# A change to a kernel

A Trainium2 kernel in Tile. Each change is traced through the code before it is run; then its result is given, and at the end why.

## The inputs

From the reference program:

~~~python
D_MODEL = 1024
BATCH = 1
SEQ = 1024
DEPTH = 1
DEC_BATCH = 8
DEC_SEQ = 8
PAST_LEN = 8192
PAGE_SIZE = 128
N_HEADS_A = 4
HEAD_K = 128
HEAD_V = 128
QK_W = N_HEADS_A * HEAD_K
WIDTH_A = N_HEADS_A * HEAD_V
QKV_W = 2 * QK_W + WIDTH_A
CONV_W = 4
CHUNK = 64
POOL_WINDOWS = (2, 4, 8, 16)
N_POOL_GROUPS = 4
POOL_GROUP = 128
WIDTH_B = N_POOL_GROUPS * POOL_GROUP
POOL_HIST = 15
D_FF = 4 * D_MODEL
EPS = 1e-6
IN_SPLITS = (QK_W, QK_W, WIDTH_A, WIDTH_A, N_HEADS_A, N_HEADS_A, WIDTH_B, D_MODEL, D_MODEL)
IN_W = 2 * QK_W + 2 * WIDTH_A + 2 * N_HEADS_A + WIDTH_B + 2 * D_MODEL
kernel_name = 'hybrid_gdn_pool_decoder_step'
_drawn_inputs = setup_inputs
def setup_inputs(seed: int = 0) -> dict:
    key = jax.random.key(seed)
    ks = jax.random.split(key, 24)
    f32 = jnp.float32
    def nrm(k, shape, scale):
        return jax.random.normal(k, shape, f32) * scale
    dt = jnp.exp(jax.random.uniform(ks[8], (DEPTH, N_HEADS_A), f32, math.log(1e-3), math.log(1e-1)))
    return {
        'x_prompt': nrm(ks[0], (BATCH, SEQ, D_MODEL), 1.0),
        'x_sample': nrm(ks[1], (DEC_BATCH, DEC_SEQ, D_MODEL), 1.0),
        'state_conv': nrm(ks[2], (DEPTH, DEC_BATCH, CONV_W - 1, QKV_W), 1.0),
        'state_pool': nrm(ks[3], (DEPTH, DEC_BATCH, POOL_HIST, WIDTH_B), 1.0),
        'state_ssm': nrm(ks[4], (DEPTH, DEC_BATCH, N_HEADS_A, HEAD_K, HEAD_V), 0.5),
        'w_in': nrm(ks[5], (DEPTH, D_MODEL, IN_W), D_MODEL ** -0.5),
        'w_conv': nrm(ks[6], (DEPTH, CONV_W, QKV_W), CONV_W ** -0.5),
        'a_log': jnp.log(jax.random.uniform(ks[7], (DEPTH, N_HEADS_A), f32, 1.0, 16.0)),
        'dt_bias': dt + jnp.log(-jnp.expm1(-dt)),
        'w_onorm': 1.0 + nrm(ks[9], (DEPTH, HEAD_V), 0.02),
        'w_pool_mix': nrm(ks[10], (DEPTH, N_POOL_GROUPS, POOL_GROUP, POOL_GROUP), POOL_GROUP ** -0.5),
        'pool_scale': 1.0 + nrm(ks[11], (DEPTH, WIDTH_B), 0.02),
        'w_a_out': nrm(ks[12], (DEPTH, WIDTH_A, D_MODEL), WIDTH_A ** -0.5),
        'w_b_out': nrm(ks[13], (DEPTH, WIDTH_B, D_MODEL), WIDTH_B ** -0.5),
        'w_o': nrm(ks[14], (DEPTH, D_MODEL, D_MODEL), D_MODEL ** -0.5),
        'g_attn': 1.0 + nrm(ks[15], (DEPTH, D_MODEL), 0.02),
        'g_mlp': 1.0 + nrm(ks[16], (DEPTH, D_MODEL), 0.02),
        'w_up': nrm(ks[17], (DEPTH, D_MODEL, D_FF), D_MODEL ** -0.5),
        'w_down': nrm(ks[18], (DEPTH, D_FF, D_MODEL), D_FF ** -0.5),
        'g_final': 1.0 + nrm(ks[19], (D_MODEL,), 0.02),
    }
def setup_inputs(seed=0):
    import zlib
    import numpy as np
    out = dict(_drawn_inputs(seed))
    spreads = {}
    factors = {'w_onorm': 8.0, 'pool_scale': 6.136, 'g_mlp': 3.396, 'g_final': 2.846}
    for name, (base, spread) in spreads.items():
        noise = np.random.default_rng([zlib.crc32(name.encode()), seed]).standard_normal(out[name].shape)
        drawn = base * np.exp(spread * noise) if base else spread * noise
        out[name] = jnp.asarray(drawn.astype(out[name].dtype))
    for name, factor in factors.items():
        out[name] = (out[name] * factor).astype(out[name].dtype)
    return out
~~~

## The kernel

This version passes the check below. Parts that the changes do not touch are left out, as marked.

~~~python
# ... lines 1 to 4 stand in the diff
import concourse.tile as tile
from concourse import mybir
F32 = mybir.dt.float32
F32R = mybir.dt.float32r
BF16 = mybir.dt.bfloat16
I32 = mybir.dt.int32
AF = mybir.ActivationFunctionType
ALU = mybir.AluOpType
PSUM = bass.MemoryType.PSUM
DRAM = bass.MemoryType.DRAM
P = 128
D = 1024
KD = D // P
NT = 1088
# ... lines 19 to 23 left out
EPS = 1e-6
WINS = (2, 4, 8, 16)
HIST = 15
CT, CB = 544, 272
G, ORDER = 8, (0, 3, 2, 1, 4, 5, 6)
# ... lines 29 to 34 left out
C_CNT = 1160
C_W = 1186
C_ID = C_W
def constants():
# ... lines 39 to 53 left out
    at = C_CNT
    for w in WINS:
        c[:, at:at + w - 1] = 1.0 / np.arange(1, w, dtype=np.float32)[None, :]
        at += w - 1
    return c
class Builder:
# ... lines 60 to 62 left out
    def name(self, s):
        self.n += 1
        return f"{s}_{self.n}"
    def tr(self, out, in_, k=P):
        self.nc.tensor.transpose(out=out, in_=in_, identity=self.ident[0:k, 0:k])
    def rsqrt(self, x, cols):
        v = self.nc.vector
        y = self.sm.tile([P, cols], F32, name=self.name("rs"), tag=f"rs{cols}", bufs=4)
        t = self.sm.tile([P, cols], F32, name=self.name("rt"), tag=f"rt{cols}", bufs=2)
        v.tensor_scalar(out=y.bitcast(I32), in0=x.bitcast(I32), scalar1=-0.5, scalar2=MAGIC,
                        op0=ALU.mult, op1=ALU.add)
        for _ in range(3):
            v.tensor_mul(t, y, y)
            v.scalar_tensor_tensor(out=t, in0=t, scalar=-0.5, in1=x, op0=ALU.mult, op1=ALU.mult)
            v.scalar_tensor_tensor(out=y, in0=t, scalar=1.5, in1=y, op0=ALU.add, op1=ALU.mult)
        return y
    def rsqrt1(self, y, s, scale, eps):
        v = self.nc.vector
        x, z, t = (self.sm.tile([P, 1], F32, name=self.name("r1"), tag=f"r1{i}", bufs=3)[0:s.shape[0], :] for i in range(3))
        v.tensor_scalar(out=x, in0=s, scalar1=scale, scalar2=eps, op0=ALU.mult, op1=ALU.add)
        v.tensor_scalar(out=y.bitcast(I32), in0=x.bitcast(I32), scalar1=-0.5, scalar2=MAGIC,
                        op0=ALU.mult, op1=ALU.add)
        v.tensor_scalar(out=z, in0=x, scalar1=-0.5, scalar2=None, op0=ALU.mult)
        for _ in range(3):
            v.scalar_tensor_tensor(out=t, in0=y, scalar=z, in1=y, op0=ALU.mult, op1=ALU.mult)
            v.scalar_tensor_tensor(out=y, in0=t, scalar=1.5, in1=y, op0=ALU.add, op1=ALU.mult)
# ... lines 89 to 97 left out
    def weights(self, src, kb, hi=None, lo=None, raw=None, pool=None, early=False):
# ... lines 99 to 101 left out
        if pool:
            hi, lo = self.big(F32R), self.big(F32R)
        elif hi is None:
            hi, lo = self.wtile("wh"), self.wtile("wl")
        hi, lo = hi[:, 0:D], lo[:, 0:D]
# ... lines 107 to 112 left out
    def wtile(self, tag):
# ... lines 114 to 116 left out
        return self.wp.tile([P, D], F32R, name=self.name(tag), tag=tag, bufs=2)
    def mm3(self, ps, wh, wl, xh, xl, first, last):
        mm = self.nc.tensor.matmul
        mm(ps, lhsT=wh, rhs=xh, start=first, stop=False)
        mm(ps, lhsT=wh, rhs=xl, start=False, stop=False)
        mm(ps, lhsT=wl, rhs=xh, start=False, stop=last)
# ... lines 123 to 128 left out
    def gemm_steps(self, w, sub, x, tb, nk=KD):
        n = TBS[tb][1]
        ps = self.psmm()
        c = slice(sub * P, (sub + 1) * P)
# ... lines 133 to 139 left out
    def drain(self, steps):
        while True:
            try:
                next(steps)
            except StopIteration as e:
                return e.value
    def pump(self, pe, side=0):
        for q, ns in ((self.side, side), (self.bulk, pe)):
# ... lines 148 to 155 left out
    def finish_until(self, q, name):
        while any(n == name for n, _ in q):
# ... lines 158 to 162 left out
    def build(self):
        tc, nc = self.tc, self.nc
        with ExitStack() as ctx, ExitStack() as ctx2:
            self.cp = ctx.enter_context(tc.tile_pool(name="cp", bufs=1))
            self.sm = ctx.enter_context(tc.tile_pool(name="sm", bufs=1))
            self.wp = ctx.enter_context(tc.tile_pool(name="wp", bufs=1))
            self.st = ctx.enter_context(tc.tile_pool(name="st", bufs=1))
            self.dp = ctx.enter_context(tc.tile_pool(name="dp", bufs=1, space=DRAM))
            ctxp = ctx.enter_context(ExitStack())
            self.pm = ctxp.enter_context(tc.tile_pool(name="pm", bufs=1, space=PSUM))
            ctxh = ctx.enter_context(ExitStack())
            self.cq = ctxh.enter_context(tc.tile_pool(name="cq", bufs=1))
            self.hp = ctxh.enter_context(tc.tile_pool(name="hp", bufs=1))
            self.xT_d = self.dp.tile([KD, P, NT], F32, name="xT_d")
            self.x1_d = self.dp.tile([KD, P, NT], F32, name="x1_d")
            self.F_d = self.dp.tile([16, 7, P, CT], F32, name="F_d")
            self.on_d = self.dp.tile([H, P, NT], F32, name="on_d")
            self.ta_d = self.dp.tile([KD, P, NT], F32, name="ta_d")
            self.tb_d = self.dp.tile([KD, P, NT], F32, name="tb_d")
            self.tz_d = self.dp.tile([H, P, NT], F32, name="tz_d")
# ... lines 183 to 187 left out
            self.bulk, self.side, self.due = deque(), deque(), {}
            rp = ctx2.enter_context(tc.tile_pool(name="rp", bufs=1, reuse_waits="tile"))
            self.rp = rp
            with tc.tile_pool(name="p0", bufs=1, reuse_waits="tile") as self.p0:
                self.start()
            with tc.tile_pool(name="g", bufs=1, reuse_waits="tile") as self.g:
                cuts = (0,) + (2, 5, 9, 18)
                for h in range(H):
                    self.bulk.extend(("gate", self.gate(*f)) for f in fills[cuts[h]:cuts[h + 1]])
                    if h < H - 1:
                        self.bulk.append((h + 1, self.head(h + 1)))
# ... lines 199 to 203 left out
                for h in range(H):
                    self.finish_until(self.bulk, h)
                    self.finish_until(self.side, (h, 1))
                    qkv = self.qkv
                    self.pump(500, 0)
                    prep = self.prepare(h, qkv)
                    self.chain(h, *qkv[0:2], prep)
                while self.bulk or self.side:
# ... lines 212 to 241 stand in the diff
        nc, a = self.nc, self.a
        warm = self.p0.tile([P, 1], F32, name="warm")
        nc.vector.memset(warm, 0.0)
        nc.scalar.activation(out=warm, in_=warm, func=AF.Exp)
        self.xt, raws = [], []
# ... lines 247 to 250 left out
        for t in range(NCH):
            rows = P if t < 8 else 64
            x = self.p0.tile([P, D], F32, name=self.name("x"), tag="x", bufs=9)
            src = a["x_prompt"][0, t * P:(t + 1) * P, :] if t < 8 else a["x_sample"].rearrange("b t d -> (b t) d")
            nc.sync.dma_start(out=x[0:rows, :], in_=src)
            self.xt.append(x)
            for i in {2: (0, 1, 2)}.get(t, ()):
                raw = self.p0.tile([P, D], F32, name=self.name("raw"), tag="raw", bufs=3)
                nc.sync.dma_start(out=raw.rearrange("p (k c) -> p k c", k=KD),
                                  in_=self.w_in(i * 512).rearrange("(k p) c -> p k c", p=P))
                raws.append(raw)
        ps = self.psch()
        self.tr(ps[:, 0:8], vec[0:8, :], 8)
# ... lines 264 to 266 left out
        self.ss = self.sm.tile([P, NCH], F32, name="ss1")
        extra = [self.wp.tile([P, D], F32R, name=f"w{i}", tag="wr", bufs=2) for i in range(2)]
        self.first = [self.weights(None, KD, raw=raws[0], early=True), self.weights(None, KD, raw=raws[1], early=True),
                      self.weights(None, KD, raw=raws[2], hi=extra[0], lo=extra[1], early=True)]
        self.stats = [self.stats1(0)]
        self.norm1(0)
        self.bulk.append((0, self.head0(0)))
        for tb in range(1, 3):
            self.norm1(tb)
            self.finish_until(self.bulk, 0)
            self.bulk.append((0, self.head0(tb)))
        self.setup()
        self.finish_until(self.bulk, 0)
    def setup(self):
# ... lines 281 to 283 left out
        vec = self.p0.tile([P, D], F32, name="vecb", tag="x", bufs=9)[:, 0:P]
# ... lines 285 to 288 left out
        ps = self.psch()
        self.tr(ps[:, 0:61], vec[0:61, :], 61)
# ... lines 291 to 299 left out
        sc = [self.p0.tile([P, D], F32, name=f"sc{i}", tag="x", bufs=9) for i in range(2)]
# ... lines 301 to 303 left out
        sp = self.p0.tile([P, D], F32, name="sp", tag="x", bufs=9)[:, 0:512]
        nc.sync.dma_start(out=sp[0:120, :], in_=a["state_pool"].rearrange("o b t c -> (o b t) c"))
        self.scT = self.cq.tile([P, 12, 24], F32, name="scT")
        ps = self.psch()
        for m in range(12):
            self.tr(ps[:, m * 24:(m + 1) * 24], sc[m // 6][0:24, m % 6 * P:(m % 6 + 1) * P], 24)
        nc.vector.tensor_copy(self.scT.rearrange("p m t -> p (m t)"), ps[:, 0:288])
        self.spT = self.cq.tile([P, 4, 120], F32, name="spT")
        ps = self.psch()
        for m in range(4):
            self.tr(ps[:, m * 120:(m + 1) * 120], sp[0:120, m * P:(m + 1) * P], 120)
        nc.vector.tensor_copy(self.spT.rearrange("p m t -> p (m t)"), ps[:, 0:480])
        zero = self.p0.tile([P, D], F32, name="zero", tag="x", bufs=9)[:, 0:512]
# ... lines 317 to 323 left out
    def stats1(self, tb):
        nc, ss = self.nc, self.ss
        n = TBS[tb][1]
        tiles = self.tiles1(tb)
        rstd = self.sm.tile([P, 3], F32, name=self.name("rstd"), tag="rs3", bufs=4)
        for j, (t, rows) in enumerate(tiles):
            junk = self.p0.tile([P, D], BF16, name=self.name("junk"), tag="junk", bufs=1)
            nc.scalar.activation(out=junk[0:rows, :], in_=self.xt[t][0:rows, :], func=AF.Square,
                                 accum_out=ss[0:rows, t:t + 1])
            self.rsqrt1(rstd[0:rows, j:j + 1], ss[0:rows, t:t + 1], 1.0 / D, EPS)
        psr = self.psch()
        for j, (t, rows) in enumerate(tiles):
            self.tr(psr[:, j * P:j * P + rows], rstd[0:rows, j:j + 1].broadcast_to([rows, P]), rows)
        rbc = self.p0.tile([P, 384], F32, name=self.name("rbc"), tag="rbc", bufs=2)
        nc.scalar.copy(out=rbc[:, 0:n], in_=psr[:, 0:n])
        return rbc
    def norm1(self, tb):
        nc = self.nc
        t0, n = TBS[tb]
        tiles = self.tiles1(tb)
        hi = self.hp.tile([P, KD, n], F32R, name=self.name("hi"), tag=f"hi{tb}", bufs=1)
        lo = self.hp.tile([P, KD, n], F32R, name=self.name("lo"), tag=f"lo{tb}", bufs=1)
        self.act.append((hi, lo))
        rbc = self.stats[tb]
        for k in range(KD):
# ... lines 349 to 357 left out
            if k % 4 == 0:
                xs = self.p0.tile([P, 4, 384], F32, name=self.name("xs"), tag="xs", bufs=2)
# ... lines 360 to 369 left out
    def gates(self):
        nc, a, v = self.nc, self.a, self.nc.vector
        A = self.g.tile([P, 512], F32, name="ga_", tag="o", bufs=2)
        B = self.g.tile([P, 512], F32, name="gb_", tag="o", bufs=2)
# ... lines 374 to 378 left out
        nc.scalar.copy(out=w[:, :, 0:8], in_=raw)
# ... lines 380 to 388 left out
        ps = self.pstr()
        for c in range(NCH):
            rows = P if c < 8 else 64
# ... lines 392 to 429 left out
        ps = self.psch()
# ... lines 431 to 443 left out
        ps = self.psch()
# ... lines 445 to 451 left out
        ps = self.psch()
# ... lines 453 to 457 left out
    def projected(self, m, tag, w):
        R = self.rp.tile([P, 1115], F32, name=self.name("R"), tag=tag, bufs=2)
# ... lines 460 to 463 left out
    def keep(self, state, tb, ps):
        nc = self.nc
        _, R, Rs = state
# ... lines 467 to 533 left out
    def prepare(self, h, qkv):
# ... lines 535 to 538 left out
        rows = lambda t, w: t[0:P * 512].rearrange("(p c) -> p c", c=512)[:, 0:w]
# ... lines 540 to 573 left out
        for _ in zip(*grow):
            self.pump(600, 600)
        return out
    def gt(self, tag, nb, bufs=2):
# ... lines 578 to 583 left out
        ps = self.pstr()
# ... lines 585 to 589 left out
    def products(self, h, qT, kT, c0, nb):
# ... lines 591 to 597 left out
        sq = self.sm.tile([P, 2, nb], F32, name=self.name("sqk"), tag=f"sqk{nb}", bufs=2)
# ... lines 599 to 606 left out
        def squares(src, which):
# ... lines 608 to 610 left out
            for i in range(nb):
                junk = g.tile([P, P], BF16, name=self.name("jk"), tag="jk", bufs=1)
# ... lines 613 to 615 left out
        ps = squares(kT, 1)
# ... lines 617 to 640 left out
    def grow(self, N, T, U):
# ... lines 642 to 648 left out
        Z = self.gt("Z", nb)
        ps = self.pstr()
# ... lines 651 to 655 left out
        ps = self.pstr()
# ... lines 657 to 661 left out
        Z = self.gt("Z", nb)
        ps = self.pstr()
# ... lines 664 to 670 left out
        ps = self.pstr()
# ... lines 672 to 682 left out
        Z = self.gt("Z", nb)
        ps = self.pstr()
# ... lines 685 to 687 left out
        nc.scalar.copy(out=Z[64:P, 0:256], in_=ps[64:P, 0:256])
        yield
        ps = self.pstr()
# ... lines 691 to 695 left out
    def chain(self, h, qT, kT, prep):
# ... lines 697 to 701 left out
        S = None
        for r in prep[0:2]:
            c0, nb, kd, vs, qk, U, br2, rq = (r[k] for k in ("c0", "nb", "kd", "vs", "qk", "U", "br2", "rq"))
            o = g.tile([P, 512], F32, name=self.name("o"), tag="o", bufs=2)
            for i in range(nb):
# ... lines 707 to 734 left out
                S = Sn
# ... lines 736 to 746 left out
    def small(self, tag, bufs=2):
# ... lines 748 to 760 left out
        ps = self.pstr()
# ... lines 762 to 802 left out
    def normed(self, h, c0, nb, o, rq):
        nc, v, g = self.nc, self.nc.vector, self.g
        so = self.sm.tile([P, nb], F32, name=self.name("so"), tag=f"so{nb}", bufs=2)
        for i in range(nb):
            junk = g.tile([P, P], BF16, name=self.name("jo"), tag="jo", bufs=1)
# ... lines 808 to 817 left out
        ps = self.pstr()
# ... lines 819 to 848 left out
    def pool_branch(self):
# ... lines 850 to 861 left out
        for gi, win in reversed(list(enumerate(WINS))):
            cnt = C_CNT + sum(WINS[:gi]) - gi
            w = self.weights(self.w_in(2056 + gi * P), KD)
            A, B = self.big(), self.big()
# ... lines 866 to 869 left out
            for tb, (t0, n) in enumerate(TBS):
                ps = self.gemm(w, 0, self.hT, tb)
                np_ = min(n, NP - t0)
                nc.scalar.copy(out=A[:, HIST + t0:HIST + t0 + np_], in_=ps[:, 0:np_])
                if np_ < n:
                    nc.scalar.copy(out=As[:, :, HIST:23], in_=ps[:, np_:n].rearrange("p (b t) -> p b t", t=8))
                tick()
            nc.gpsimd.tensor_copy(pt[:, gi, 0:15], A[:, NP:NP + 15])
            nc.gpsimd.tensor_copy(pt[:, gi, 15:79].rearrange("p (b t) -> p b t", t=8), As[:, :, HIST:23])
            L = HIST + NP
            src, srcs, step = A, As, 1
            other, others = B, Bs
            Cc = self.big() if win > 2 else None
            Cs = self.mx.tile([P, 8, 23], F32, name=self.name("Cs"), tag="As", bufs=4) if win > 2 else None
            while step < win:
                lo = 2 * step - 1
                v.tensor_tensor(out=other[:, lo:L], in0=src[:, lo:L], in1=src[:, lo - step:L - step], op=ALU.add)
                v.tensor_tensor(out=others[:, :, lo:23], in0=srcs[:, :, lo:23], in1=srcs[:, :, lo - step:23 - step],
                                op=ALU.add)
                if src is A:
                    src, srcs, other, others = other, others, Cc, Cs
                else:
                    src, srcs, other, others = other, others, src, srcs
                step *= 2
            pl = self.big()
            v.scalar_tensor_tensor(out=pl[:, win - 1:NP], in0=src[:, HIST + win - 1:L], scalar=1.0 / win,
                                   in1=A[:, HIST + win - 1:L], op0=ALU.mult, op1=ALU.subtract)
            v.tensor_tensor(out=pl[:, 0:win - 1], in0=src[:, HIST:HIST + win - 1], in1=C[:, cnt:cnt + win - 1],
                            op=ALU.mult)
            v.tensor_tensor(out=pl[:, 0:win - 1], in0=pl[:, 0:win - 1], in1=A[:, HIST:HIST + win - 1],
                            op=ALU.subtract)
            v.scalar_tensor_tensor(out=pl[:, NP:NT].rearrange("p (b t) -> p b t", t=8), in0=srcs[:, :, HIST:23],
                                   scalar=1.0 / win, in1=As[:, :, HIST:23], op0=ALU.mult, op1=ALU.subtract)
            pend.append((ticks + 3, self.pool_mix(gi, wm, pl)))
# ... lines 904 to 906 left out
        for f in self.rest:
            for i, _ in enumerate(f):
# ... lines 909 to 912 left out
        t = self.big()
        ps = self.psch()
        for gi in range(4):
            self.tr(ps[0:79, gi * P:(gi + 1) * P], pt[:, gi, :])
# ... lines 917 to 920 left out
    def pool_mix(self, gi, wm, pl):
        nc, v = self.nc, self.nc.vector
        hi, lo = self.big(F32R), self.big(F32R)
        for tb, (t0, n) in enumerate(TBS):
            ps = self.psch()
            nc.tensor.matmul(ps[:, 0:n], lhsT=wm[:, gi * P:(gi + 1) * P], rhs=pl[:, t0:t0 + n], start=True, stop=True)
            nc.scalar.activation(out=hi[:, t0:t0 + n], in_=ps[:, 0:n], func=AF.Copy, scale=self.p_scale(gi))
            v.scalar_tensor_tensor(out=lo[:, t0:t0 + n], in0=ps[:, 0:n], scalar=self.p_scale(gi),
                                   in1=hi[:, t0:t0 + n].bitcast(F32), op0=ALU.mult, op1=ALU.subtract)
            if tb < 2:
                yield True
        self.ob[gi] = hi, lo
    def sub(self, tiles):
        return lambda k, tb: tuple(t[:, TBS[tb][0]:TBS[tb][0] + TBS[tb][1]] for t in tiles[k])
    def split(self, hi, lo, f, eng=None):
        self.nc.scalar.copy(out=hi, in_=f)
        (eng or self.nc.vector).tensor_tensor(out=lo, in0=f, in1=hi.bitcast(F32), op=ALU.subtract)
    def gate_z(self, h):
# ... lines 939 to 941 left out
        hi, lo = self.big(F32R), self.big(F32R)
        for tb, (t0, n) in enumerate(TBS):
            on, t = self.tmp(), self.tmp()
            nc.gpsimd.dma_start(out=on[:, 0:n], in_=self.on_d[h, :, t0:t0 + n])
            nc.gpsimd.dma_start(out=t[:, 0:n], in_=self.tz_d[h, :, t0:t0 + n])
            v.tensor_tensor(out=on[:, 0:n], in0=on[:, 0:n], in1=t[:, 0:n], op=ALU.mult)
            self.split(hi[:, t0:t0 + n], lo[:, t0:t0 + n], on[:, 0:n])
# ... lines 949 to 956 stand in the diff
                u = []
                for i, (x, d) in enumerate(((self.oa, self.ta_d), (self.ob, self.tb_d))):
                    wk = [t[:, 4 * i:4 * i + 4, :] for t in w]
                    t = self.tmp()
                    nc.sync.dma_start(out=t[:, 0:n], in_=d[m, :, t0:t0 + n])
                    ps = self.gemm(wk, 0, self.sub(x), tb, 4)
                    v.scalar_tensor_tensor(out=t[:, 0:n], in0=t[:, 0:n], scalar=1.0, in1=ps, op0=ALU.add, op1=ALU.mult)
                    u.append(t)
                v.tensor_tensor(out=u[0][:, 0:n], in0=u[0][:, 0:n], in1=u[1][:, 0:n], op=ALU.add)
                for c in range(2):
                    lo, hi = max(t0, c * CT), min(t0 + n, (c + 1) * CT)
                    if lo < hi:
# ... lines 969 to 974 stand in the diff
        self.npp = getattr(self, "npp", -1) + 1
        return self.pp(("b1", "b2", "b1", "b3")[self.npp % 4])
    def halves(self, t):
# ... lines 978 to 985 stand in the diff
        cols = slice(c * CT, (c + 1) * CT)
        for i in range(KD):
            kt, j = i // 2, i % 2
            m = kt + 4 * j
            w = self.weights(self.a["w_o"][0, :, m * P:(m + 1) * P], KD)
            x = self.tmp()
            nc.sync.dma_start(out=x, in_=self.xT_d[m, :, cols])
            ps = self.ppn()
            for b in range(2):
                for k in range(KD):
                    xh, xl = (t[:, k % 2, b * CB:(b + 1) * CB] for t in self.mg[c][k // 2])
                    self.mm3(ps[:, b, 0:CB], w[0][:, k, :], w[1][:, k, :], xh, xl, k == 0, k == KD - 1)
            if c == 1 and i in (1, 4):
                self.norm2(0, self.acc0, i == 4)
            v.scalar_tensor_tensor(out=self.halves(x), in0=ps[:, :, 0:CB], scalar=0.5, in1=self.halves(x),
                                   op0=ALU.mult, op1=ALU.add)
            nc.gpsimd.dma_start(out=self.x1_d[m, :, cols], in_=x)
            if j == 0:
                F = self.fp.tile([P, 7, CB], F32, name=self.name("F"), tag="F", bufs=1)
            nc.scalar.activation(out=F[:, 2 * j:2 * j + 2, :], in_=self.halves(x), func=AF.Copy, scale=self.g_mlp(m))
            if i == 0:
                nc.scalar.activation(out=acc, in_=x, func=AF.Square)
            else:
                t = self.tmp()
                nc.scalar.activation(out=t, in_=x, func=AF.Square)
                nc.gpsimd.tensor_tensor(out=acc, in0=acc, in1=t, op=ALU.add)
# ... lines 1012 to 1017 stand in the diff
                sub(4, 1, 0)
                sub(5, 3, 4)
                sub(1, 3, 1)
                sub(6, 2, 5)
                for q, s in enumerate((0, 2, 5, 4, 1, 3, 6)):
                    self.split(ops[q][0][:, kt, :], ops[q][1][:, kt, :], F[:, s, :])
        if c == 0:
            self.acc0 = acc
        else:
            self.acc1 = acc
    def norm2(self, c, acc, second):
        nc, v = self.nc, self.nc.vector
        cuts = [(b, j, min(P, CB - j * P)) for b in range(2) for j in range(3)]
# ... lines 1031 to 1037 stand in the diff
            for n, (b, j, rows) in enumerate(cuts):
                v.tensor_scalar(out=ss[0:rows, n:n + 1], in0=ps[0:rows, n:n + 1], scalar1=1.0 / D, scalar2=EPS,
# ... lines 1040 to 1046 stand in the diff
    def a_raw(self, i):
        if not hasattr(self, "raws"):
            self.raws, self.aops, self.ss_ = {}, {}, {}
        if i < 16 and i not in self.raws:
            tag = ("wr", "wl")[i % 2]
            self.raws[i] = [self.wp.tile([P, 4, 256], F32, name=self.name("raw"), tag=tag, bufs=2) for _ in range(2)]
            for j, t in enumerate(self.raws[i]):
                self.nc.sync.dma_start(out=t, in_=self.a["w_up"][0, j * 512:(j + 1) * 512, i * 256:(i + 1) * 256]
                                       .rearrange("(k p) c -> p k c", p=P))
    def a_op(self, i, q):
        if i >= 16:
            return
        nc, v = self.nc, self.nc.vector
        half = lambda t, n: t[:, :, n * P:(n + 1) * P]
        r0, r1 = self.raws[i]
        a11, a21, a12, a22 = half(r0, 0), half(r0, 1), half(r1, 0), half(r1, 1)
        if q == 2:
            self.ss_[i] = self.fp.tile([P, 3, 512], F32, name=self.name("S"), tag="F", bufs=1)
        S = [self.ss_[i][:, n, :].rearrange("p (k c) -> p k c", k=4) for n in range(3)] if q >= 2 else None
        if q == 2:
            v.tensor_tensor(out=S[0], in0=a21, in1=a22, op=ALU.add)
            v.tensor_tensor(out=S[1], in0=S[0], in1=a11, op=ALU.subtract)
        elif q == 4:
            v.tensor_tensor(out=S[2], in0=a11, in1=a21, op=ALU.subtract)
# ... lines 1071 to 1077 stand in the diff
    def product(self, i, q, ps, c, first):
        ah, al = self.aops[i, q]
        bh, bl = self.B[c][q]
        mm, out = self.nc.tensor.matmul, ps[:, c, 0:CB]
        for k in range(4):
# ... lines 1083 to 1085 left out
    def up_pair(self, i, cs, side):
        nc, v = self.nc, self.nc.vector
        sl = slice(cs[0], cs[-1] + 1)
        at = lambda t: self.halves(t)[:, sl, :]
        b1, b2, b3 = (self.pp(t) for t in ("b1", "b2", "b3"))
        c1, c16, c5, c167, h21 = (None,) * 5
        def run(q, ps, first):
            for c in cs:
                self.product(i, q, ps, c, first)
        def copied(ps, t=None):
            t = self.tmp() if t is None else t
            nc.scalar.copy(out=at(t), in_=ps[:, sl, 0:CB])
            return t
        def done(src, t, row, n):
            rb = self.rb.rearrange("p (c n t) -> p n c t", c=2, n=2)[:, n, sl, :]
            v.scalar_tensor_tensor(out=at(t), in0=src, scalar=0.0, in1=rb, op0=ALU.max, op1=ALU.mult)
            nc.scalar.activation(out=at(t), in_=at(t), func=AF.Square)
            if (row, n) != (0, 1):
                keep(t, (0, 1, 5)[row + n])
        def keep(t, q):
            nc.sync.dma_start(out=self.F_d[i, q].rearrange("p (c t) -> p c t", c=2)[:, sl, :], in_=at(t))
        def less(o, a, b, q):
            nc.gpsimd.tensor_tensor(out=at(o), in0=at(a), in1=at(b), op=ALU.subtract)
            keep(o, q)
# ... lines 1110 to 1167 stand in the diff
                if g and n == 0:
# ... lines 1169 to 1199 stand in the diff
            _, _, f, args = self.ev.pop(0)
# ... lines 1201 to 1209 stand in the diff
        for j in range(2):
            src = self.a["w_down"][0, g * 512:(g + 1) * 512, pp * 512:(pp + 1) * 512]
            self.nc.sync.dma_start(out=r[j].rearrange("p (k c) -> p k c", k=2),
                                   in_=src.rearrange("(k j p) c -> j p k c", j=2, p=P)[j])
        self.raws[g, pp, "d"] = [[t.rearrange("p (n i c) -> p i n c", i=2, c=P)[:, i] for t in r] for i in range(2)]
    def da_sum(self, g, pp, q):
        po = self.nc.gpsimd
        (a11, a12), (a21, a22) = self.raws[g, pp, "d"]
        if (g, pp) not in self.ss_:
            if (g, pp) == (0, 0):
                t = self.fp.tile([P, 3, 512], F32, name=self.name("S"), tag="F", bufs=1)
                S = [t[:, n, :] for n in (0, 1, 2, 1)]
            else:
                t, u = (self.wp.tile([P, D], F32, name=self.name("S"), tag="wh", bufs=2) for _ in range(2))
                S = [z[:, n * 512:(n + 1) * 512] for z in (t, u) for n in range(2)]
            self.ss_[g, pp] = [s.rearrange("p (n c) -> p n c", c=P) for s in S]
        S = self.ss_[g, pp]
        if q == 3:
            po.tensor_tensor(out=S[0], in0=a21, in1=a22, op=ALU.add)
        elif q == 2:
            po.tensor_tensor(out=S[1], in0=S[0], in1=a11, op=ALU.subtract)
        elif q == 4:
            po.tensor_tensor(out=S[2], in0=a11, in1=a21, op=ALU.subtract)
        elif q == 5:
            po.tensor_tensor(out=S[3], in0=a12, in1=S[1], op=ALU.subtract)
# ... lines 1235 to 1253 stand in the diff
        xv = lambda i, n: self.xs[pp, i, c][:, :, n * CB:(n + 1) * CB]
        def run(q, ps, first):
            for j, g in enumerate(gs):
                ah, al = self.aops[g, pp, q]
                bh, bl = (t.rearrange("p (k t) -> p k t", k=2) for t in self.bops[g, c, q])
                for p in range(2):
                    for k in range(2):
                        for n, (l, r) in enumerate(((ah, bh), (ah, bl), (al, bh))):
                            nc.tensor.matmul(ps[:, p, 0:CB], lhsT=l[:, k, p, :], rhs=r[:, k, :],
                                             start=first and j + k + n == 0,
                                             stop=j == len(gs) - 1 and k == 1 and n == 2, skip_group_check=not first)
        def copied(ps):
            t = self.halves(self.tmp())
            nc.scalar.copy(out=t, in_=ps[:, :, 0:CB])
# ... lines 1268 to 1297 stand in the diff
            def side():
                self.t += len(gs)
                self.events(self.t)
                if todo:
# ... lines 1302 to 1341 stand in the diff
            nc.sync.dma_start(out=self.o["y_prompt"][0, t0:t0 + n, :], in_=y[0:n, :])
        if n < rows:
            nc.sync.dma_start(out=self.o["y_sample"].rearrange("b t d -> (b t) d")[t0 + n - NP:t0 + rows - NP, :],
                              in_=y[n:rows, :])
_INS = ["x_prompt", "x_sample", "state_conv", "state_pool", "state_ssm", "w_in", "w_conv", "a_log", "dt_bias",
# ... lines 1347 to 1351 left out
def kernel(**inputs):
    import concourse.bacc as bacc
    from concourse.bass_utils import run_bass_kernel_spmd
# ... lines 1355 to 1363 left out
    return tuple(r.results[0][f"out_{n}_dram"] for n, _ in _OUTS)
~~~

## The check

Each version is built for the chip and then run in the instruction-level simulator with its race detector on. The run must end, and the outputs must be finite and agree with the reference within bounds. A version can fail by a data race, a semaphore race, a deadlock, NaN or inf, wrong values, a read of memory that it has not written, or a refusal by the build. The simulator fills memory that was never written with NaN and refuses most reads of bytes that still belong to an earlier tile. Tile gives a tile its slot at its first write; tiles of one tag take their slots in the order in which the code first writes them, while other ready work may be reordered; a deadlock over slots is found when the kernel is built.

## Change 1, to the kernel above

~~~diff
--- before.py
+++ after.py
@@ -1,4 +1,5 @@
 from collections import deque
+from heapq import heappop, heappush
 from contextlib import ExitStack
 import numpy as np
 import concourse.bass as bass
@@ -212,30 +213,31 @@
                     self.pump(1e4, 1e4)
                 self.rest = [self.gate(*f) for f in fills[cuts[H]:]]
             ctx2.close()
-            right = lambda nm: ctx.enter_context(tc.tile_pool(name=nm, bufs=1, side="right", reuse_waits="tile"))
-            self.X = right("X")
+            right = lambda nm, to: to.enter_context(tc.tile_pool(name=nm, bufs=1, side="right", reuse_waits="tile"))
+            ctxx = ExitStack()
+            self.X = right("X", ctxx)
             with tc.tile_pool(name="mx", bufs=1, side="right", reuse_waits="tile") as self.mx:
                 self.pool_branch()
                 ctxh.close()
-                self.Ya = ctx.enter_context(tc.tile_pool(name="Ya", bufs=1, reuse_waits="tile"))
-                self.Yb = ctx.enter_context(tc.tile_pool(name="Yb", bufs=1, reuse_waits="tile"))
+                self.Y = ctx.enter_context(tc.tile_pool(name="Y", bufs=1, reuse_waits="tile"))
                 self.outs()
             del self.mx
             ctxp.close()
+            ctxx.close()
+            self.X = right("Z", ctx)
+            self.places = ([(-300, ("Y", n)) for n in (16, 17)] + [(-290, ("X", n)) for n in range(18)]
+                           + [(-270 + n // 8, ("Y", n)) for n in range(16)])
             with tc.tile_pool(name="pu", bufs=1, space=PSUM, reuse_waits="tile") as self.pu:
-                self.fp = right("fp")
+                self.fp = right("fp", ctx)
                 self.rb = self.fp.tile([P, NT], F32, name="rb")
                 self.B = []
                 self.project(0)
                 self.project(1)
-                self.up_all()
-                self.down_all()
+                with tc.manual_schedule():
+                    self.up_all()
+                    self.down_all()
     def big(self, dt=F32):
         return self.X.tile([P, NT], dt, name=self.name("big"), tag="big", bufs=18)
-    def bigy(self, dt=F32, b=False):
-        if b:
-            return self.Yb.tile([P, NT], dt, name=self.name("bigyb"), tag="bigyb", bufs=8)
-        return self.Ya.tile([P, NT], dt, name=self.name("bigy"), tag="bigy", bufs=10)
     def tmp(self):
         return self.st.tile([P, 544], F32, name=self.name("tmp"), tag="tmp", bufs=5)
     def start(self):
@@ -949,8 +951,8 @@
         self.oa.append((hi, lo))
     def outs(self):
         nc, v = self.nc, self.nc.vector
-        self.mg = [[tuple(self.bigy(F32R, not c).rearrange("p (m t) -> p m t", m=2) for _ in range(2)) for _ in range(4)]
-                   for c in range(2)]
+        y = [self.place(("Y", n), F32R).rearrange("p (m t) -> p m t", m=2) for n in range(16)]
+        self.mg = [[(y[8 * c + 2 * k], y[8 * c + 2 * k + 1]) for k in range(4)] for c in range(2)]
         for m in range(KD):
             w = self.weights([self.a[k][0, :, m * P:(m + 1) * P] for k in ("w_a_out", "w_b_out")], KD)
             for tb, (t0, n) in enumerate(TBS):
@@ -969,6 +971,13 @@
                         g = self.mg[c][m // 2]
                         at = slice(lo - c * CT, hi - c * CT)
                         self.split(g[0][:, m % 2, at], g[1][:, m % 2, at], u[0][:, lo - t0:hi - t0])
+    def place(self, at, dt):
+        pool, n = at
+        return {"X": self.X, "Y": self.Y}[pool].tile([P, NT], dt, name=self.name("z"), tag=f"z{n}", bufs=1)
+    def slot(self, until, dt=F32R):
+        at = heappop(self.places)[1]
+        heappush(self.places, (until, at))
+        return self.place(at, dt)
     def pp(self, tag="b1"):
         return self.pu.tile([P, 2, 512], F32, name=self.name("pp"), tag=tag, bufs={"b1": 2}.get(tag, 1))
     def ppn(self):
@@ -978,8 +987,7 @@
         return t.rearrange("p (b t) -> p b t", b=2)
     def project(self, c):
         nc, v = self.nc, self.nc.vector
-        home = lambda q: self.big(F32R) if c == 0 or q < 2 else self.bigy(F32R, q < 6)
-        ops = [tuple(home(q).rearrange("p (k t) -> p k t", k=4) for _ in range(2)) for q in range(7)]
+        ops = [tuple(self.slot(2 * q - 12).rearrange("p (k t) -> p k t", k=4) for _ in range(2)) for q in range(7)]
         self.B.append(ops)
         home = (self.fp, "tq") if c == 0 else (self.st, "acc")
         acc = home[0].tile([P, CT], F32, name=self.name("acc"), tag=home[1], bufs=1)
@@ -1012,6 +1020,7 @@
             if j == 1:
                 if i == KD - 1 and c == 1:
                     self.a_raw(0)
+                    self.a_raw(1)
                     self.a_op(0, 0)
                     self.a_op(0, 1)
                 sub = lambda o, a, b: v.tensor_tensor(out=F[:, o, :], in0=F[:, a, :], in1=F[:, b, :], op=ALU.subtract)
@@ -1031,7 +1040,7 @@
         if not second:
             ss = self.sm.tile([P, 6], F32, name=self.name("ss2"), tag="ms6", bufs=2)
             v.memset(ss, 1.0)
-            ps = self.ppn()[:, 0, :]
+            ps = self.pp()[:, 0, :]
             for n, (b, j, rows) in enumerate(cuts):
                 nc.tensor.matmul(ps[0:rows, n:n + 1], lhsT=acc[:, b * CB + j * P:b * CB + j * P + rows],
                                  rhs=self.one, start=True, stop=True)
@@ -1040,7 +1049,7 @@
                                 op0=ALU.mult, op1=ALU.add)
             self.rstd2 = self.rsqrt(ss, 6)
             return
-        ps = self.ppn()
+        ps = self.pp()
         for n, (b, j, rows) in enumerate(cuts):
             self.tr(ps[:, b, j * P:j * P + rows], self.rstd2[0:rows, n:n + 1].broadcast_to([rows, P]), rows)
         nc.scalar.copy(out=self.halves(self.rb[:, c * CT:(c + 1) * CT]), in_=ps[:, :, 0:CB])
@@ -1071,7 +1080,7 @@
         elif q == 5:
             v.tensor_tensor(out=S[1], in0=a12, in1=S[1], op=ALU.subtract)
         src = (a11, a12, S and S[1], S and S[0], S and S[2], S and S[1], a22)[q]
-        t = self.bigy(F32R)
+        t = self.slot(q - 216 if i == 0 else 14 * (i - 16) + 2 * q + 2)
         hi, lo = (t[:, n * 512:(n + 1) * 512].rearrange("p (k c) -> p k c", k=4) for n in range(2))
         self.split(hi, lo, src)
         self.aops[i, q] = hi, lo
@@ -1110,58 +1119,64 @@
         def plus(ps, t):
             v.tensor_tensor(out=at(t), in0=at(t), in1=ps, op=ALU.add)
         run(0, b1, True)
+        side(0)
         c1 = copied(b1, self.fp.tile([P, CT], F32, name=self.name("tq"), tag="tq", bufs=1))
-        side(0)
         run(1, b2, True)
+        side(1)
         plus(b2[:, sl, 0:CB], c1)
         done(at(c1), c1, 0, 0)
-        side(1)
         run(2, b1, False)
+        side(2)
         c16 = copied(b1)
-        side(2)
         run(3, b3, True)
+        side(3)
         c5 = copied(b3)
-        side(3)
         run(4, b1, False)
+        side(4)
         c167 = copied(b1)
         plus(at(c167), c5)
         done(at(c5), c5, 1, 1)
-        side(4)
         run(5, b3, False)
+        side(5)
         plus(b3[:, sl, 0:CB], c16)
         done(at(c16), c16, 0, 1)
         t2, t4 = (self.wp.tile([P, D], F32, name=self.name("t24"), tag="wh", bufs=2)[:, 0:CT] for _ in range(2))
         less(c167, c16, c1, 3)
         less(c16, c5, c16, 4)
         less(t2, c5, c167, 2)
-        side(5)
         run(6, b1, False)
+        side(6)
         h21 = self.tmp()
         done(b1[:, sl, 0:CB], h21, 1, 0)
         less(t4, h21, t2, 6)
-        side(6)
     def up_all(self):
         def first(q):
+            self.t += 1
             if q + 2 < 7:
                 self.a_op(0, q + 2)
-            if q == 0:
-                self.a_raw(1)
             if q in (1, 4):
                 self.norm2(1, self.acc1, q == 4)
+        def second(q):
+            self.t += 1
+            if q == 0:
+                self.a_raw(2)
+            self.a_op(1, q)
+        self.t = -224
         self.up_pair(0, (0,), first)
-        self.up_pair(0, (1,), lambda q: self.a_op(1, q))
+        self.up_pair(0, (1,), second)
         for i in range(1, 16):
             def side(q):
+                self.t += 2
                 if q == 0:
-                    self.a_raw(i + 1)
+                    self.a_raw(i + 2)
                 self.a_op(i + 1, q)
                 if i == 14 and q == 3:
                     self.plan_down()
                 elif i == 15:
-                    self.events(2 * q - 12)
+                    self.events(self.t)
             self.up_pair(i, (0, 1), side)
     def plan_down(self):
-        self.steps, self.t = [], 0
+        self.steps = []
         for g in range(G):
             order = [(0, 0), (0, 1), (1, 1), (1, 0)]
             for n, (c, pp) in enumerate(order if g % 2 == 0 else [(1 - c, pp) for c, pp in order]):
@@ -1169,31 +1184,34 @@
                     self.steps[-1][0].append(g)
                 else:
                     self.steps.append(([g], c, pp))
-        use, t = {}, 0
+        use, self.until, t = {}, {}, 0
         for gs, c, pp in self.steps:
             for n, q in enumerate(ORDER):
                 for j, g in enumerate(gs):
-                    use.setdefault(("A", g, pp, q), t + n * len(gs) + j)
-                    use.setdefault(("B", g, c, q), t + n * len(gs) + j)
+                    for k in (("A", g, pp, q), ("B", g, c, q)):
+                        use.setdefault(k, t + n * len(gs) + j)
+                        self.until[k] = t + n * len(gs) + j + 1
             t += 7 * len(gs)
         self.end, self.bops, self.ev = t, {}, []
         at = lambda t, f, *args: self.ev.append((t, len(self.ev), f, args))
         for (kind, g, n, q), u in use.items():
             if kind == "B":
                 at(u - 13, self.db_load, g, n, q)
-                at(u - 5, self.db_op, g, n, q)
+                at(u - 6, self.db_op, g, n, q)
+                at(u - 5, self.low, "B", g, n, q)
             else:
                 u = 2 * u - 8 if (g, n) == (0, 0) else u
                 if q == 0:
-                    at(u - 16, self.da_raw, g, n)
+                    at(u - 20, self.da_raw, g, n)
                 if 2 <= q < 6:
-                    at(max(u - 9, -12), self.da_sum, g, n, q)
-                at(u - 5, self.da_op, g, n, q)
+                    at(max(u - 10, -12), self.da_sum, g, n, q)
+                at(u - 6, self.da_op, g, n, q)
+                at(u - 5, self.low, "A", g, n, q)
         for n, (pp, c) in enumerate(((0, 0), (1, 0), (1, 1), (0, 1))):
             at(7 * n - 8, self.x_load, pp, c)
         at(self.end - 40, self.g_load)
         self.ev.sort(key=lambda e: e[:2])
-        self.xs, self.ys = {}, {}
+        self.xs, self.ys, self.lows = {}, {}, {}
         self.events(-15)
     def events(self, t):
         while self.ev and self.ev[0][0] <= t:
@@ -1201,9 +1219,9 @@
             f(*args)
     def x_load(self, pp, c):
         for i in range(2):
-            x = self.xs[pp, i, c] = self.bigy(b=True).rearrange("q (p t) -> q p t", p=2)
+            x = self.xs[pp, i, c] = self.slot(1e6, F32).rearrange("q (p t) -> q p t", p=2)
             for p in range(2):
-                self.nc.scalar.dma_start(out=x[:, p, :], in_=self.x1_d[4 * pp + 2 * p + i, :, c * CT:(c + 1) * CT])
+                self.nc.sync.dma_start(out=x[:, p, :], in_=self.x1_d[4 * pp + 2 * p + i, :, c * CT:(c + 1) * CT])
     def da_raw(self, g, pp):
         tag = ("wr", "wl")[pp]
         r = [self.wp.tile([P, D], F32, name=self.name("raw"), tag=tag, bufs=2) for _ in range(2)]
@@ -1235,19 +1253,25 @@
     def da_op(self, g, pp, q):
         (a11, a12), (a21, a22) = self.raws[g, pp, "d"]
         S = self.ss_.get((g, pp), (None,) * 4)
-        t = self.big(F32R) if pp else self.bigy(F32R)
+        t = self.slot(self.until["A", g, pp, q])
         hi, lo = (t[:, n * 512:(n + 1) * 512].rearrange("p (n c) -> p n c", c=P) for n in range(2))
-        self.split(hi, lo, (a11, a12, S[1], S[0], S[2], S[3], a22)[q])
+        f = (a11, a12, S[1], S[0], S[2], S[3], a22)[q]
+        self.nc.scalar.copy(out=hi, in_=f)
+        self.lows["A", g, pp, q] = hi, lo, f
         self.aops[g, pp, q] = [t.rearrange("p (k b) c -> p k b c", k=2) for t in (hi, lo)]
     def db_load(self, g, c, q):
-        t = self.big(F32R)
+        t = self.slot(self.until["B", g, c, q])
         hi, lo = (t[:, n * CT:(n + 1) * CT] for n in range(2))
         self.nc.sync.dma_start(out=lo.bitcast(F32).rearrange("p (k t) -> p k t", k=2),
                                in_=self.F_d[2 * g:2 * g + 2, q, :, c * CB:(c + 1) * CB].rearrange("k p t -> p k t"))
         self.bops[g, c, q] = hi, lo
     def db_op(self, g, c, q):
         hi, lo = self.bops[g, c, q]
-        self.split(hi, lo, lo.bitcast(F32))
+        self.nc.scalar.copy(out=hi, in_=lo.bitcast(F32))
+        self.lows["B", g, c, q] = hi, lo, lo.bitcast(F32)
+    def low(self, *k):
+        hi, lo, f = self.lows.pop(k)
+        self.nc.vector.tensor_tensor(out=lo, in0=f, in1=hi.bitcast(F32), op=ALU.subtract)
     def down_step(self, gs, c, pp, side):
         nc, v, po = self.nc, self.nc.vector, self.nc.gpsimd
         b1, b2, b3 = (self.pp(t) for t in ("b1", "b2", "b3"))
@@ -1268,30 +1292,15 @@
             return t
         def add(x, t, eng):
             eng.tensor_tensor(out=x, in0=x, in1=t, op=ALU.add)
-        run(0, b1, True)
-        c1 = copied(b1)
-        add(xv(0, 0), c1, po)
-        side()
-        run(3, b3, True)
-        add(xv(1, 1), b3[:, :, 0:CB], v)
-        side()
-        run(2, b1, False)
-        c16 = copied(b1)
-        add(xv(0, 1), c16, po)
-        side()
-        run(1, b2, True)
-        add(xv(0, 0), b2[:, :, 0:CB], v)
-        side()
-        run(4, b1, False)
-        c167 = copied(b1)
-        add(xv(1, 1), c167, po)
-        side()
-        run(5, b3, False)
-        add(xv(0, 1), b3[:, :, 0:CB], v)
-        side()
-        run(6, b1, False)
-        add(xv(1, 0), b1[:, :, 0:CB], v)
-        side()
+        for q in ORDER:
+            b = {0: b1, 3: b3, 2: b1, 1: b2, 4: b1, 5: b3, 6: b1}[q]
+            run(q, b, q in (0, 1, 3))
+            side()
+            if q in (0, 2, 4):
+                x = xv(*{0: (0, 0), 2: (0, 1), 4: (1, 1)}[q])
+                add(x, copied(b), po)
+            else:
+                add(xv(*{3: (1, 1), 1: (0, 0), 5: (0, 1), 6: (1, 0)}[q]), b[:, :, 0:CB], v)
     def down_all(self):
         todo = []
         for n, (gs, c, pp) in enumerate(self.steps):
@@ -1302,40 +1311,61 @@
                     todo.pop(0)()
             self.down_step(gs, c, pp, side)
             if n == len(self.steps) - 3:
-                todo.extend(lambda j=j, c=c, s=s: self.last_half(c, j, s) for j in range(5) for s in range(2))
+                self.outputs(c)
+                todo.extend(lambda j=j, c=c: self.last_tile(c, j, (0, 1)) for j in range(5))
+                todo.append(lambda c=c: self.last_rstd(c))
             elif n == len(self.steps) - 2:
-                todo.extend(lambda j=j, c=c: self.last_half(c, j, 1) for j in range(5))
+                self.outputs(c)
+                todo.extend(lambda j=j, c=c: (self.last_tile(c, j, (1,)), self.last_out(1 - c, j)) for j in range(5))
         for f in todo:
             f()
         for j in range(5):
-            self.last_half(c, j, 0)
+            self.last_tile(c, j, (0,))
+        self.last_rstd(c)
+        for j in range(5):
+            self.last_out(c, j)
     def g_load(self):
-        self.gf = self.big()[:, 0:D]
+        self.gf = self.slot(1e6, F32)[:, 0:D]
         self.nc.gpsimd.dma_start(out=self.gf, in_=self.a["g_final"].unsqueeze(0).broadcast_to([P, D]))
-    def last_half(self, c, j, s):
+    def outputs(self, c):
+        sq = self.sm.tile([P, 2, 6], F32, name=self.name("sqf"), tag="sqf", bufs=2)
+        self.nc.vector.memset(sq, 0.5)
+        self.ys[c] = sq, [self.slot(1e6, F32)[:, 0:D] for _ in range(5)], {}
+    def last_tile(self, c, j, halves):
         nc, v = self.nc, self.nc.vector
+        sq, y, held = self.ys[c]
         rows = min(P, CT - j * P)
-        if (c, j) not in self.ys:
-            sq = self.sm.tile([P, 2], F32, name=self.name("sqf"), tag="sqf", bufs=6)
-            self.ys[c, j] = self.big()[0:rows, 0:D], sq[0:rows, :]
-        y, sq = self.ys[c, j]
-        half = slice(s * 512, (s + 1) * 512)
-        ps = self.ppn()[0:rows, 0, :] if c == 0 and s == 0 else self.pp()[0:rows, 0, :]
-        for m in range(4):
-            self.tr(ps[:, m * P:(m + 1) * P], self.xs[s, m % 2, c][:, m // 2, j * P:j * P + rows])
-        junk = self.tmp()[0:rows, 0:512]
-        nc.scalar.activation(out=junk, in_=ps, func=AF.Square, accum_out=sq[:, s:s + 1])
-        done = (c, j, "half") in self.ys
-        self.ys[c, j, "half"] = True
-        if not done:
-            v.tensor_tensor(out=y[:, half], in0=ps, in1=self.gf[0:rows, half], op=ALU.mult)
-            return
-        ms, rstd = (self.sm.tile([P, 1], F32, name=self.name(t), tag=t, bufs=2)[0:rows, :] for t in ("msf", "rsf"))
-        v.tensor_tensor(out=ms, in0=sq[:, 0:1], in1=sq[:, 1:2], op=ALU.add)
-        self.rsqrt1(rstd, ms, 1.0 / D, EPS)
-        other = slice((1 - s) * 512, (2 - s) * 512)
-        nc.scalar.activation(out=y[:, other], in_=y[:, other], func=AF.Copy, scale=rstd)
-        v.scalar_tensor_tensor(out=y[:, half], in0=ps, scalar=rstd, in1=self.gf[0:rows, half], op0=ALU.mult, op1=ALU.mult)
+        if len(halves) == 2 or j % 2 == 0:
+            self.pair = self.pp() if halves != (0,) or j != 2 else self.pp("b2")
+        for s in halves:
+            ps = self.pair[0:rows, s if len(halves) == 2 else j % 2, :]
+            for m in range(4):
+                self.tr(ps[:, m * P:(m + 1) * P], self.xs[s, m % 2, c][:, m // 2, j * P:j * P + rows])
+        for s in halves:
+            ps = self.pair[0:rows, s if len(halves) == 2 else j % 2, :]
+            junk = self.tmp()[0:rows, 0:512]
+            nc.scalar.activation(out=junk, in_=ps, func=AF.Square, accum_out=sq[0:rows, s, j:j + 1])
+            half = slice(s * 512, (s + 1) * 512)
+            if halves == (0,):
+                held[j] = ps
+            else:
+                v.tensor_tensor(out=y[j][0:rows, half], in0=ps, in1=self.gf[0:rows, half], op=ALU.mult)
+    def last_rstd(self, c):
+        v, sq = self.nc.vector, self.ys[c][0]
+        x = self.sm.tile([P, 6], F32, name=self.name("msf"), tag="ms6", bufs=2)
+        v.tensor_tensor(out=x, in0=sq[:, 0, :], in1=sq[:, 1, :], op=ALU.add)
+        v.tensor_scalar(out=x, in0=x, scalar1=1.0 / D, scalar2=EPS, op0=ALU.mult, op1=ALU.add)
+        self.ys[c, "rstd"] = self.rsqrt(x, 6)
+    def last_out(self, c, j):
+        nc, v = self.nc, self.nc.vector
+        _, ys, held = self.ys[c]
+        rows = min(P, CT - j * P)
+        y, rstd = ys[j][0:rows, :], self.ys[c, "rstd"][0:rows, j:j + 1]
+        todo = slice(512, D) if held else slice(0, D)
+        nc.scalar.activation(out=y[:, todo], in_=y[:, todo], func=AF.Copy, scale=rstd)
+        if held:
+            v.scalar_tensor_tensor(out=y[:, 0:512], in0=held[j], scalar=rstd, in1=self.gf[0:rows, 0:512],
+                                   op0=ALU.mult, op1=ALU.mult)
         t0 = c * CT + j * P
         n = max(0, min(rows, NP - t0))
         if n:
~~~

### Trace

1. Hunks in order.
 - Import of `heappop, heappush`.
 - Pools: `X` is closed and reopened as "Z"; `Ya`/`Yb` merge into `Y`; `self.places` holds 36 places; `manual_schedule` wraps up and down.
 - `outs`: `mg` on Y0..Y15. New `place`/`slot` with tags `z{n}`, bufs 1.
 - `project`: operands through `slot`; `a_raw(1)` earlier. `norm2`: PSUM tag b1 instead of the `ppn` rotation.
 - `a_op`: slot with an `until`. `up_pair`: each `side(q)` moves ahead of the PSUM evacuation. `up_all`: clock `self.t` from -224.
 - `plan_down`: `until` table, new event offsets (`da_raw` u-20, `da_sum` u-10, `da_op`/`db_op` u-6, `low` u-5).
 - `x_load` on sync; `da_op`/`db_op` split into copy and `low`.
 - `down_step` becomes a loop with `side()` before evacuation; output tail rewritten around `sqf`, `ms6`, `held`.

2. Pools. Right side: X is opened, mx opened and closed, X closed, Z opened, fp opened; the nesting is last in, first out. Y has 18 tags of one [P, NT] tile, the same as 10 + 8 before; Z has 18 like `big`. The `sm` tiles that change are few and small. This closes.

3. Places in `project`. Fourteen pops for c=0 take Y16, Y17, X0..X11; fourteen for c=1 take X12..X17 and Y0..Y7. Does writing Y0..Y7 destroy `mg`? Those are `mg[0]`, read only by `project(0)`. `a_op(0,0)` and `a_op(0,1)` take Y8 and Y9, part of `mg[1]`; they come at i=7 after the `mm3` loop, so every reader is already in the code. Closed.

4. Clock and `a_op`. `first` gives t=-223..-217, `second` -216..-210. For i≥1, t = -208 + 14(i-1) + 2q, so i=15 has t = -12 + 2q.
 - `a_op(0,2..6)` take Y10..Y14, `a_op(1,0)` takes Y15. `a_op(1,1)` takes the place with until -216, that of `a_op(0,0)`, whose last run precedes `second(0)`. Closed.
 - Middle trip: `a_op(2,1)` pops until -208, operand (1,0), whose run in pair 1 is issued. Closed.
 - Last: B operands have until 2q-12, the time at which run q of i=15 has been written. Closed.

5. `a_raw`: raws[1] takes both `wl` slots, raws[2] both `wr`. raws[2] is loaded at `second(0)`, after `a_op(0,6)` in `first(4)`. `a_raw(i + 2)` reuses the tag of raws[i], whose last `a_op` came in pair i-1. Closed.

6. PSUM. b1 has 2 buffers, b2 and b3 one each, two banks apiece: 8 banks. `norm2(1, ...)` runs in `first(1)` and `first(4)` while the pair's b1 is live, so it takes the other b1 buffer and finishes reading it in the call. `rb` chunk 1 is written at `first(4)`, before pair (1,) reads it. Closed.

7. Steps of `plan_down`: step 0 is [0], c=0, pp=0 at t=0; step 1 is [0], c=0, pp=1 at t=7; step 2 is c=1, pp=1 at t=14. `ORDER` is (0,3,2,1,4,5,6).
 - A(0,0): u = 2n-8. q=3 sums at -12, q=2 sums at -12, q=5 at -8. S[3] aliases S[1] there; does sum 5 overwrite S[1] before `low` of q=2 reads it? `low` is at u-5 = -9, before -8. Closed.
 - Places at t=-12: 28 B plus 7 A(15) plus 1 spare make 36. Run 0 has freed four B places and one A place, so 6 are free, against 2 `da_op` and 2 `db_load`. Closed.

8. A(0,1): u = 7+n. `da_raw(0,1)` is at -13, run at t=-12, on `wl`; raws[15] was last read by `a_op(15,6)` in pair 14. Closed. Sums: q=3 has n=1, u=8, event time max(8-10, -12) = -2. That is t at i=15, q=5, so `da_sum(0,1,3)` is written inside `side(5)` of the last up pair.

9. Tag "wh" at that point. `da_sum` for any pair other than (0,0) takes
 `t, u = (self.wp.tile([P, D], F32, name=self.name("S"), tag="wh", bufs=2) for _ in range(2))`.
 `po.tensor_tensor(out=S[0], in0=a21, in1=a22, op=ALU.add)` is the first write of `t`, so `t` takes one of two slots. The up pair uses the same tag:
 `t2, t4 = (self.wp.tile([P, D], F32, name=self.name("t24"), tag="wh", bufs=2)[:, 0:CT] for _ in range(2))`.
 In pair 15 the code order is now: `side(5)` with the first write of S.t; `less(t2, c5, c167, 2)`; `run(6)`; `side(6)`; `less(t4, h21, t2, 6)`.
 Question: can t4 find a slot? S.t has one and t2 the other; the t2/t4 of pair 14 are finished.

10. Can S.t be released before t4? Its readers include `da_op(0,1,3)` at u-6 = 2 and its `low` at 3, both in the down phase; `side(6)` at t=0 runs only events up to 0, among them `da_sum(0,1,2)` at -1, which reads S[0] and writes S[1], still in S.t. So S.t stays live past t4.
 Can t2 be released? `less(t4, h21, t2, 6)` itself reads t2 while making the first write of t4. The slot of t2 is free only after that instruction, and the instruction needs a slot first. The wait is circular.

11. Does a reorder escape it? S.t comes before t4 in the code, and tiles of one tag are first written in code order. The later readers of S.t cannot help either: they follow in the down phase, and one of them, GpSimd's own `da_sum(0,1,5)`, which reads S[1], is kept behind `less(t4, h21, t2, 6)` under `manual_schedule`. GpSimd also holds both the sum and `less`, and `manual_schedule` keeps them in the order written. The cycle stands on every schedule.

12. Comparison with the earlier text as arithmetic: u-9 gave -1, which `events(2 * q - 12)` met at q=6, and that `side(6)` stood after `less(t4, ...)`. Both t2 and t4 then had all accessors written before S.t asked for a slot. The new offset moves the sum to `side(5)`, and the moved `side(6)` would have put even a -1 event ahead of t4.

13. Other places, briefly. `low` takes F32 SBUF operands on VectorE, legal there. `sqf` is filled with 0.5 before partial rows are accumulated, so `last_rstd` reads only written bytes. In the tail, three b1/b2 pairs hold the five c halves: j=0 and j=2 as pairs of banks, with j=4 a third; the j=2 pair is on b2, so b1's two buffers and b2 suffice. No earlier build fault appears.

14. Weighing. Places, raws and PSUM close by count. The tag "wh" does not: three tiles (S.t, t2, t4) must be live at once in two slots, at i=15, q=6, on every schedule. The forecast is a slot deadlock, found when the kernel is built.

Verdict before the run: it deadlocks (chance of passing: 4 in 100).

### Result

The version deadlocked.

~~~text
DeadlockException: Deadlock detected!
Tile t24_1924_12974 (needed by I-13021, InstTensorTensor from kernel.py::1117) is waiting for a slot of tag 'wh' of pool 'wp' (bufs=2); all of that tag's slots are held by S_1921_12967, t24_1923_12973.
If the tiles on a line above must be live at the same time, raise bufs= for their tag or give some of them another tag.
  line 1391, in kernel: with tile.TileContext(nc) as tc:
~~~

## Trying a fix

Steps 8 to 10 already found this fault: tag 'wh' has bufs=2, S_1921 and t24_1923 (t2) hold both slots, and t24_1924 (t4) is the third tile, first written by the `less` that still reads t2. While `S`, t2 and t4 share tag 'wh' with bufs=2 and `side(6)` stays ahead of `less(t4, h21, t2, 6)`, every `S` outside (0, 0) must start after t4, so after `side(6)` at t=0.

~~~diff
--- before.py
+++ after.py
@@ -1205,5 +1205,5 @@
                     at(u - 20, self.da_raw, g, n)
                 if 2 <= q < 6:
-                    at(max(u - 10, -12), self.da_sum, g, n, q)
+                    at(max(u - 10, -12 if (g, n) == (0, 0) else 1), self.da_sum, g, n, q)
                 at(u - 6, self.da_op, g, n, q)
                 at(u - 5, self.low, "A", g, n, q)
~~~

Only pair (0, 1) moves: its sums q=3 and q=2 go from -2 and -1 to 1, the first `side` of the down phase, after t2 and t4 have all their uses. The event order stays q=3, 2, 4, and `da_op` follows at 2 and 3, so S[0] and S[1] are written in time. No place or buffer is added. The risk left is a fault in the untraced place counts or the rewritten output tail that the build stop hid. Chance of passing: 85 in 100.

The patched version passed the check.

The patched version passed, which confirms the slot cycle and shows no second fault that the check finds; it was not run on a chip. The patch cures the fault: `t2` and `t4` are written out before `S` of (0, 1) asks for a slot. The cost is that the block's first two sums are no longer issued within the last up pair. By the same count, `u - 9` again, with `side(6)` back behind `less(t4, h21, t2, 6)`, would also break the cycle; that version was not run.

## Why change 1 failed

The rule that decides is the check's: a tile takes its slot at its first write, and tiles of one tag are first written in code order. So two slots of `wh` cannot serve a third tile whose first write still reads the second, while the first has a later read that `manual_schedule` keeps behind that write.

Before the change, the first sum of (0, 1) came only with a `side(6)` that stood after `less(t4, h21, t2, 6)`, and that order protected these lines.

On a chip. The build stops while the instructions are being ordered, so no program exists and nothing reaches a chip.

The trace in hindsight. Right cause. Steps 8 to 10 decided it. Recounted against the code: 36 places, six free at -12, clock -12 + 2q, sums at -2 and -1. One side remark is incomplete: step 13 says "`low` takes F32 SBUF operands", which holds for its inputs, but its output `lo` is F32R, as in `split`. Step 11 leaned partly on what `manual_schedule` does, a guess. The trace named no second fault, and the pass of the patched version, whose data checks did run, bears that out.

To carry over. When a change moves a callback earlier within a step, or shifts its event time, list the tiles of each shared tag in first-write order across the seam, and count those still to be read against `bufs`.
